# A change to a kernel

A Trainium2 kernel in Tile. Each change is traced through the code before it is run; then its result is given, and at the end why.

## The inputs

From the reference program:

~~~python
D_MODEL = 1024
BATCH = 1
SEQ = 512
DEPTH = 2
N_MIXERS = 2
N_A = (DEPTH + 1) // 2
N_B = DEPTH // 2
D_RNN = D_MODEL
LRU_BLOCKS = 16
LRU_BW = D_RNN // LRU_BLOCKS
LRU_CONV = 4
LRU_C = 8.0
RWKV_N = 64
RWKV_H = D_MODEL // RWKV_N
R_DECAY = 64
R_AAA = 64
R_GATE = 160
GN_EPS = 64e-5
D_FF = 3 * D_MODEL
FFN_CONV = 3
RMS_EPS = 1e-6
kernel_name = 'hybrid_rglru_rwkv7_convffn'
_drawn_inputs = setup_inputs
def setup_inputs(seed: int = 0) -> dict:
    key = jax.random.key(seed)
    ks = iter(jax.random.split(key, 48))
    f32 = jnp.float32
    nrm = lambda shape, scale: jax.random.normal(next(ks), shape, f32) * scale
    uni = lambda shape, lo, hi: jax.random.uniform(next(ks), shape, f32, lo, hi)
    d = D_MODEL
    u_a = uni((N_A, D_RNN), 0.9, 0.999)
    a_init = u_a ** (1.0 / LRU_C)
    return {
        'x': nrm((BATCH, SEQ, d), 1.0),
        'lru_norm': 1.0 + nrm((N_A, d), 0.02),
        'lru_w_in': nrm((N_A, d, 2 * D_RNN), d ** -0.5),
        'lru_b_in': nrm((N_A, 2 * D_RNN), 0.01),
        'lru_conv_w': nrm((N_A, LRU_CONV, D_RNN), LRU_CONV ** -0.5),
        'lru_conv_b': nrm((N_A, D_RNN), 0.01),
        'lru_gate_w': nrm((N_A, 2, LRU_BLOCKS, LRU_BW, LRU_BW), LRU_BW ** -0.5),
        'lru_gate_b': nrm((N_A, 2, LRU_BLOCKS, LRU_BW), 0.01),
        'lru_lambda': jnp.log(a_init) - jnp.log1p(-a_init),
        'lru_w_out': nrm((N_A, D_RNN, d), D_RNN ** -0.5),
        'lru_b_out': nrm((N_A, d), 0.01),
        'rwkv_norm': 1.0 + nrm((N_B, d), 0.02),
        'rwkv_mix': uni((N_B, 6, d), 0.0, 1.0),
        'rwkv_w_rkv': nrm((N_B, 3, d, d), d ** -0.5),
        'rwkv_w0': uni((N_B, d), -5.0, -1.0),
        'rwkv_w1': nrm((N_B, d, R_DECAY), d ** -0.5),
        'rwkv_w2': nrm((N_B, R_DECAY, d), 0.1 * R_DECAY ** -0.5),
        'rwkv_a0': nrm((N_B, d), 0.1),
        'rwkv_a1': nrm((N_B, d, R_AAA), d ** -0.5),
        'rwkv_a2': nrm((N_B, R_AAA, d), 0.1 * R_AAA ** -0.5),
        'rwkv_g1': nrm((N_B, d, R_GATE), d ** -0.5),
        'rwkv_g2': nrm((N_B, R_GATE, d), R_GATE ** -0.5),
        'rwkv_k_k': 0.85 + nrm((N_B, d), 0.05),
        'rwkv_k_a': 1.0 + nrm((N_B, d), 0.05),
        'rwkv_r_k': nrm((N_B, RWKV_H, RWKV_N), 0.1),
        'rwkv_ln_w': 1.0 + nrm((N_B, d), 0.02),
        'rwkv_ln_b': nrm((N_B, d), 0.01),
        'rwkv_w_out': nrm((N_B, d, d), d ** -0.5),
        'ffn_norm': 1.0 + nrm((DEPTH, d), 0.02),
        'ffn_w_up': nrm((DEPTH, d, 2 * D_FF), d ** -0.5),
        'ffn_conv_w': nrm((DEPTH, FFN_CONV, D_FF), FFN_CONV ** -0.5),
        'ffn_conv_b': nrm((DEPTH, D_FF), 0.01),
        'ffn_w_down': nrm((DEPTH, D_FF, d), D_FF ** -0.5),
        'final_norm': 1.0 + nrm((d,), 0.02),
    }
def setup_inputs(seed=0):
    import zlib
    import numpy as np
    out = dict(_drawn_inputs(seed))
    spreads = {}
    factors = {'lru_norm': 3.71,
     'lru_gate_b': 8.0,
     'lru_b_out': 16.467,
     'rwkv_norm': 3.418,
     'rwkv_w1': 8.0,
     'rwkv_w2': 8.0,
     'rwkv_a0': 2.97,
     'rwkv_a1': 3.14,
     'rwkv_a2': 3.123,
     'rwkv_k_k': 3.48,
     'rwkv_ln_w': 50.344,
     'rwkv_ln_b': 64.0,
     'ffn_conv_b': 28.751,
     'final_norm': 8.036,
     'ffn_norm': 8.0}
    for name, (base, spread) in spreads.items():
        noise = np.random.default_rng([zlib.crc32(name.encode()), seed]).standard_normal(out[name].shape)
        drawn = base * np.exp(spread * noise) if base else spread * noise
        out[name] = __import__('jax').numpy.asarray(drawn.astype(out[name].dtype))
    for name, factor in factors.items():
        out[name] = (out[name] * factor).astype(out[name].dtype)
    return out
~~~

## The kernel

This version passes the check below. Parts that the changes do not touch are left out, as marked.

~~~python
from contextlib import ExitStack
import concourse.bass as bass
import concourse.tile as tile
from concourse import mybir
from concourse.masks import make_identity
F32 = mybir.dt.float32
F32R = mybir.dt.float32r
AF = mybir.ActivationFunctionType
ALU = mybir.AluOpType
AX = mybir.AxisListType
PSUM = bass.MemoryType.PSUM
DRAM = bass.MemoryType.DRAM
P = 128
D = 1024
T = 512
KB = D // P
DFF = 3072
FB = DFF // P
C = 64
NC = T // C
EPS = 1e-6
# ... lines 22 to 27 stand in the diff
     ("rwkv_norm", 8), ("rwkv_w0", 8), ("rwkv_a0", 8), ("rwkv_k_k", 8)],
    [("rwkv_mix", 48), ("rwkv_k_a", 8), ("rwkv_r_k", 8), ("rwkv_ln_w", 8),
     ("rwkv_ln_b", 8), ("ffn_norm", 16)],
    [("ffn_conv_w0", 72), ("ffn_conv_b0", 24)],
# ... lines 32 to 39 stand in the diff
        xh, xl = x
        nc.tensor.matmul(ps, wh, xh, start=start, stop=False)
        nc.tensor.matmul(ps, wh, xl, start=False, stop=False)
        nc.tensor.matmul(ps, wl, xh, start=False, stop=stop)
    def push(self, task, lane=0):
        self.tasks[lane].append(task)
    def background(self, n, lane=0):
        tasks = self.tasks[lane]
        self.due[lane] += n
        while self.due[lane] >= 1:
            self.due[lane] -= 1
            while tasks and next(tasks[0], None) is None:
                tasks.pop(0)
    def drain(self):
        for lane, tasks in enumerate(self.tasks):
            while tasks:
                self.background(1, lane)
    def bank(self, name="ps"):
        return self.psum.tile([P, 512], F32, tag="bank", name=name, bufs=8)
    def b4(self, dt, shape, name):
        return self.xsp.tile([P] + list(shape), dt, tag="b4", name=name, bufs=N4)
    def pair(self, name):
        t = self.b4(F32R, (2, T), name)
        return t[:, 0], t[:, 1]
    def split(self, src, hi, lo, dve=False):
        (self.nc.vector.tensor_copy if dve else self.nc.scalar.copy)(hi, src)
        self.nc.vector.tensor_tensor(lo, src, hi.bitcast(F32), ALU.subtract)
    def plan_weights(self):
        I = self.I
        plan = []
        def add(w, r0, c0, k=2):
            plan.append((w[r0 : r0 + k * P, c0 : c0 + D // k].rearrange("(k p) c -> p k c", p=P), k))
        def full(w, groups, rows=8):
# ... lines 73 to 132 left out
    def project_gen(self, xs, evac, nob=4, kb=8, kc=2, join=2):
        pss = [self.bank(f"acc{o}") for o in range(nob)]
        n = kb // kc
        for cs in [[c] for c in range(n - join)] + [list(range(max(n - join, 0), n))]:
            ws = [self.next_weights() for _ in cs]
            for o in range(nob):
                for c, (wh, wl) in zip(cs, ws):
                    for k in range(kc):
# ... lines 141 to 143 left out
                        if k % 2:
                            if kk == kb - 1:
                                evac(o, pss[o])
                            last = o == nob - 1 and k == kc - 1 and c == cs[-1]
                            half = len(cs) == 2 and 2 * o + 2 == nob and k == kc - 1 and c == cs[-1]
                            yield c + 1 if last else c if half else 0
    def project(self, *args, after=None, rate=2, rate1=0, **kw):
        for c in self.project_gen(*args, **kw):
            self.background(rate)
            self.background(rate1, 1)
            if c and after:
                after(c - 1)
    def setup(self):
        self.tasks, self.due = ([], [], []), [0, 0, 0]
        nc, tc, ctx = self.nc, self.tc, self.ctx
        self.const = ctx.enter_context(tc.tile_pool(name="const", bufs=1))
        self.psum = ctx.enter_context(tc.tile_pool(name="psum", bufs=1, space=PSUM))
        self.xsp = ctx.enter_context(tc.tile_pool(name="xsp", bufs=1))
        dram = ctx.enter_context(tc.tile_pool(name="dram", bufs=1, space=DRAM))
        self.xd = dram.tile([P, KB, T], F32, name="xd")
        self.tgd = dram.tile([160, T], F32, name="tgd")
        c = self.const
        self.x = c.tile([P, KB, T], F32, name="x")
        self.ident = c.tile([P, P], F32, name="ident")
        make_identity(nc, self.ident)
        self.inv_d = c.tile([P, 1], F32, name="inv_d")
        nc.vector.memset(self.inv_d, 1.0 / D)
        half = lambda i: slice(i * 64, i * 64 + 64)
        self.masks = ms = [c.tile([P, 2, C], F32, name=f"mask{q}") for q in range(2)]
        for q in range(2):
            nc.gpsimd.memset(ms[q], 1.0)
            for e in range(2):
                for z in range(2):
# ... lines 177 to 183 stand in the diff
            r = 0
            for name, n in group:
                self.col[name] = g * P + r
                r += n
    def load_params(self):
        nc, I = self.nc, self.I
        raw = self.xsp.tile([P, 4, P], F32, tag="sq", name="pvraw", bufs=3)
        nc.vector.memset(raw, 0.0)
        for g, group in enumerate(PARAMS):
            r = 0
            for name, n in group:
                if name.startswith("ffn_conv"):
                    src = I[name[:-1]][int(name[-1])]
                else:
                    src = I[name]
                dims = " ".join("abcde"[: len(src.shape)])
# ... lines 200 to 203 left out
    def params_group(self, g):
        ps = self.bank("pvps")
        self.nc.tensor.transpose(ps[:, :P], self.pvraw[:, g, :], self.ident)
        self.nc.vector.tensor_copy(self.pv[:, g * P : (g + 1) * P], ps[:, :P])
    def params_rest(self):
# ... lines 209 to 212 left out
        self.om = self.const.tile([P, 48], F32, name="om")
        self.oka = self.const.tile([P, 8], F32, name="oka")
        self.nkk = self.const.tile([P, 8], F32, name="nkk")
# ... lines 216 to 223 left out
        self.sqacc = self.xsp.tile([P, T], F32, tag="sq", name="sqacc", bufs=3)
    def norm_block(self, cb, gain, room=None):
        nc = self.nc
        xb = self.x[:, cb, :]
        hi, lo = room or self.pair(f"xs{cb}")
        nc.scalar.mul(hi, xb, gain)
        nc.vector.scalar_tensor_tensor(lo, xb, gain, hi.bitcast(F32), ALU.mult, ALU.subtract)
        if cb == 0:
            nc.scalar.activation(self.sqacc, xb, AF.Square)
        else:
            sq = self.xsp.tile([P, T], F32, tag="sq", name="sq", bufs=3)
            nc.scalar.activation(sq, xb, AF.Square)
            nc.vector.tensor_tensor(self.sqacc, self.sqacc, sq, ALU.add)
        return hi, lo
    def norm_end(self):
        nc = self.nc
        ps = self.bank("ssq")
        for b in range(4):
            nc.tensor.matmul(ps[:, b : b + 1], self.sqacc[:, b * P : (b + 1) * P], self.inv_d, start=True, stop=True)
        ms = self.xsp.tile([P, 4], F32, tag="ms", name="ms", bufs=2)
        nc.vector.tensor_scalar(ms, ps[:, :4], EPS, None, ALU.add)
        return self.inverse_root(ms)
    def inverse_root(self, ms):
        nc = self.nc
        rs = self.xsp.tile([P, 4], F32, tag="rs", name="rs", bufs=2)
        nc.gpsimd.tensor_tensor(rs, ms, self.mhalf.to_broadcast([P, 4]), ALU.pow)
        pb = self.bank("rbc")
        for b in range(4):
            nc.tensor.matmul(pb[:, b * P : (b + 1) * P], rs[:, b : b + 1].to_broadcast([P, P]), self.ident, start=True, stop=True)
        rb = self.xsp.tile([P, T], F32, tag="sq", name="rb", bufs=3)
        nc.scalar.copy(rb, pb)
        return rb
    def load_x(self):
        nc = self.nc
# ... lines 258 to 270 stand in the diff
        self.ssq = self.const.tile([P, 4, 4], F32, name="ssq4")
        xs = []
        def block(cb):
            ps = self.bank("xT")
            for b in range(4):
                nc.tensor.transpose(ps[:, b * P : (b + 1) * P], xin[cb // 2][:, b, cb % 2 * P : cb % 2 * P + P], self.ident)
            hi, lo = self.pair(f"xs{cb}")
# ... lines 278 to 284 stand in the diff
                self.tc.keep_in_program_order(nc.scalar.activation(sq, xin[i][:, b, :], AF.Square, accum_out=self.ssq[:, b, i : i + 1]))
        return xs, block, squares
    def lru(self):
        nc, tc, I = self.nc, self.tc, self.I
        xs, block, squares = self.load_x()
        with tc.tile_pool(name="lru", bufs=1) as pool:
            def t(tag, bufs, dt=F32, n=T):
                return pool.tile([P, n], dt, tag=tag, name=tag, bufs=bufs)
            for cb in range(2):
                block(cb)
            self.weights_split(1)
            for cb in range(2, 4):
                block(cb)
# ... lines 298 to 301 left out
            def gate_weights():
# ... lines 303 to 307 left out
                nc.vector.reciprocal(s, s)
# ... lines 309 to 331 left out
                for g in range(2):
                    graws.append(self.b4(F32, (8, P), "graw"))
                    nc.gpsimd.memset(graws[g], 0.0)
                    for e in range(2):
                        src = I["lru_gate_w"][0, g].rearrange("(b e) c d -> e c b d", e=2)[e]
# ... lines 337 to 341 left out
            st, us, rbs = {}, {}, []
            def first(c):
                if c < 2:
                    block(4 + 2 * c)
# ... lines 346 to 352 stand in the diff
                    ms = self.xsp.tile([P, 4], F32, tag="ms", name="ms", bufs=2)
                    nc.vector.tensor_reduce(ms, self.ssq, AX.X, ALU.add)
                    nc.vector.tensor_scalar(ms, ms, 1.0 / D, EPS, ALU.mult, ALU.add)
                    rbs.append(self.inverse_root(ms))
            def take(b, ps):
                u = us[b] = t("u", 4, n=T + 3)
                nc.vector.tensor_copy(u[:, 0:3], nb[:, b : b + 1].to_broadcast([P, 3]))
                nc.vector.tensor_tensor(u[:, 3:], ps, rbs[0], ALU.mult)
            def gates(b):
                u = us.pop(b)
# ... lines 363 to 371 left out
                pr, pi = self.bank("pr"), self.bank("pi")
                self.mm3(pr, (gh[:, 0, b, :], gl[:, 0, b, :]), (xh, xl), True, True)
# ... lines 374 to 377 left out
                nc.scalar.activation(r, pr, AF.Sigmoid, bias=self.vec("lru_gate_b", b))
# ... lines 379 to 397 left out
            def branch(b, ps):
                yn[b] = t("yn", 4)
                nc.vector.tensor_tensor(yn[b], ps, rbs[0], ALU.mult)
            def gated(bs):
# ... lines 402 to 404 left out
                for b in bs:
# ... lines 406 to 410 left out
                        ox = pool.tile([P, 2, T], F32R, tag="out", name="out", bufs=4)
                        oh, ol = ox[:, 0], ox[:, 1]
                    self.split(hs, oh, ol)
# ... lines 414 to 425 stand in the diff
            def fin(b, ps):
                xb = self.x[:, b, :]
                nc.vector.scalar_tensor_tensor(xb, ps, self.vec("lru_b_out", b), xb, ALU.add, ALU.add)
                xs2[b] = self.norm_block(b, self.vec("ffn_norm", b))
            for g in range(2):
                self.project(outs, lambda o, ps: fin(g * 4 + o, ps))
        return xs2
    def ffn(self, l, xs, finish, after=None):
        nc, tc = self.nc, self.tc
        last = l == 1
        with tc.tile_pool(name=f"ffn{l}", bufs=1) as pool:
# ... lines 437 to 443 left out
            if last:
                xtok = pool.tile([P, 4, D], F32, name="xtok")
            def by_tokens():
                for b in range(4):
                    for h in range(2):
                        ps = self.bank("xtk")
                        for j in range(4):
                            nc.tensor.transpose(ps[:, j * P : (j + 1) * P], self.x[:, h * 4 + j, b * P : (b + 1) * P], self.ident)
                        nc.scalar.copy(xtok[:, b, h * 512 : (h + 1) * 512], ps)
# ... lines 453 to 530 left out
    def lora_weights(self):
        nc, I = self.nc, self.I
        self.lora = {}
        def rows(name):
# ... lines 535 to 570 left out
    def rwkv(self):
        nc, tc = self.nc, self.tc
        x = self.x
        with tc.tile_pool(name="rbig", bufs=1) as big:
            PC = big.tile([P, KB, NC], F32, name="PC")
            selk = big.tile([P, KB, 8], F32, name="selk")
# ... lines 577 to 579 left out
            with tc.tile_pool(name="rl", bufs=1) as pool:
                AR, BK = ([again(f"{part}{i}", 4, 4, 4 * C) for i in range(2)] for part in ("AR", "BK"))
                mk, mr = self.rwkv_lora_k(pool, AR, BK, early)
            LTs = {}
            with tc.tile_pool(name="rk", bufs=1) as pool:
                mv = self.rwkv_krv(pool, mk, mr, AR, BK, PC, selk, LTs)
            with tc.tile_pool(name="rch", bufs=1) as pool:
                return self.rwkv_chunks(pool, mv, AR, BK, PC, selk, LTs, again)
    def mix(self, i, cb, at=None, late=False, dve=False):
        nc, h = self.nc, self.x
        mt = self.xsp.tile([P, T], F32, tag="sq", name="mt", bufs=3)
# ... lines 591 to 602 left out
        for cb in range(len(out), KB):
# ... lines 604 to 609 left out
    def outer(t, b):
        return t[b // 4][:, b % 4].rearrange("p c (q t) -> p c q t", t=C)[:, :, 0::3, :]
    @staticmethod
    def bytok(t):
        return t.rearrange("p (c q t) -> p c q t", q=2, t=C)
    def rwkv_lora(self, xs):
# ... lines 616 to 619 left out
        ps = {}
        self.mk, rbs = [], []
        def first(*keys):
# ... lines 623 to 638 left out
        rb = rbs[0]
        self.first = ps, rb
    def rwkv_lora_k(self, pool, AR, BK, early):
        nc, I = self.nc, self.I
        (ps, rb), mk = self.first, self.mk
# ... lines 644 to 674 left out
        def second():
# ... lines 676 to 680 left out
            for name, r in (("w2", 0), ("a2", 64)):
                raw = self.b4(F32, (D,), "l2raw")
                nc.sync.dma_start(raw[0:64, :], I["rwkv_" + name][0])
                nc.sync.dma_start(raw[64:128, :], I["rwkv_" + name][0])
                hi, lo = self.b4(F32R, (D,), "l2h"), self.b4(F32R, (D,), "l2l")
                nc.scalar.copy(hi, raw)
                nc.vector.tensor_tensor(lo[r : r + 64, :], raw[r : r + 64, :], hi[r : r + 64, :].bitcast(F32), ALU.subtract)
# ... lines 688 to 691 left out
            for b in range(KB):
                s = slice(b * P, (b + 1) * P)
                ps = self.bank("l2w")
# ... lines 695 to 699 left out
                for c in range(4):
                    nc.vector.tensor_tensor_scan(AR[b // 4][:, b % 4, c, C : 3 * C], kp, sg[:, c * P : (c + 1) * P], 0.0, ALU.mult, ALU.add)
                ps = self.bank("l2a")
                nc.tensor.matmul(ps, ws[1][0][:, s], ta, start=True, stop=False)
                nc.tensor.matmul(ps, ws[1][1][64:128, s], ta[64:128, :], start=False, stop=True)
                nc.scalar.activation(self.inner(BK, b), self.bytok(ps), AF.Sigmoid, bias=self.vec("rwkv_a0", b))
                yield 1
        self.push(second())
        mr = []
        def rest():
            for cb in range(4):
                v = early[cb // 2]
                mr.append(self.mix(0, cb, (v[:, cb % 2, 0], v[:, cb % 2, 1])))
# ... lines 713 to 742 stand in the diff
        bytok = self.bytok
        def prepare(g):
            ssq = self.bank("ssq")
            for j in range(4):
# ... lines 747 to 749 left out
                Lc, rr, a, ko = self.inner(AR, b), self.outer(AR, b), self.inner(BK, b), self.outer(BK, b)
                sq, pinv, fac, kp = t("tmp", 2), t("pinv", 2), t("fac", 1), t("kp", 1)
                nc.scalar.activation(bytok(pinv), Lc, AF.Exp, scale=DECAY_C)
                nc.scalar.activation(bytok(sq), ko, AF.Square, scale=self.vec("rwkv_k_k", b))
                if g == 0:
                    nc.vector.tensor_scalar(bytok(fac), a, self.vec("rwkv_k_a", b), self.oka[:, b : b + 1], ALU.mult, ALU.add)
                else:
# ... lines 757 to 763 stand in the diff
                (nc.scalar.copy if g else nc.vector.tensor_copy)(rr, pp[:, :, :, 1:])
                nc.vector.tensor_tensor(Lc, ko, pp[:, :, :, 0:C], ALU.mult)
                nc.vector.tensor_tensor(ko, bytok(kp), bytok(fac), ALU.mult)
                nc.scalar.copy(PC[:, b, :], pad[:, :, C])
                yield 1
            ss = t("tmp", 2)[0:8]
            nc.scalar.copy(ss, ssq[0:8])
            yield 1
# ... lines 772 to 793 stand in the diff
            rr = self.outer(AR, b)
            nc.vector.tensor_tensor(rr, bytok(ps), rr, ALU.mult)
        def trail(i, out, first):
            gen = self.mixes(i, out)
# ... lines 798 to 808 stand in the diff
    def project_tokens(self, xs, evac):
        nc = self.nc
        pss = [self.bank(f"acc{o}").rearrange("p (e n) -> p e n", e=2) for o in range(2)]
        for c in range(2):
            wh, wl = self.next_weights()
            for b in range(4):
                s = slice(b * P, (b + 1) * P)
                ps = pss[b // 2][:, b % 2, :]
                for k in range(4):
                    kk = c * 4 + k
                    hh, hl = xs[kk]
# ... lines 820 to 826 left out
    def solve(self, H, AR, BK, LTs):
        nc = self.nc
        half = lambda i: slice(i * 64, i * 64 + 64)
        O = self.b4(F32, (32, 32), "O")
        if H:
            v = self.big.tile([P, 2, 32, 32], F32, tag="LT1", name="DA", bufs=1)
            D0, A = v[:, 0], v[:, 1]
        else:
            D0 = self.b4(F32, (32, 32), "D0")
        by = lambda t, c, h: t.rearrange("p (c i h) t -> p c i h t", c=4, h=2)[:, c : c + 2, :, h, :]
        for c in range(0, 4, 2):
            for h in range(2):
                pv = self.bank("aab").rearrange("p (c i t) -> p c i t", c=2, t=C)
# ... lines 840 to 852 left out
        if not H:
            A = self.b4(F32, (32, 32), "A")
# ... lines 855 to 868 left out
        xn = self.b4(F32, (32, 32), "XN")
        nc.vector.transpose(xn.rearrange("p u s -> p s u"), X.rearrange("p t s -> p s t"))
        yield 1
        for q in range(2):
            hi = slice(q * 64 + 32, q * 64 + 64)
            nc.scalar.copy(LT[hi, :, 32:64], LT[hi, :, 0:32])
            nc.gpsimd.memset(LT[hi, :, 0:32], 0.0)
        yield 1
        m1 = self.b4(F32, (32, 32), "M1")
        for q in range(2):
            lo, hi = slice(q * 64, q * 64 + 32), slice(q * 64 + 32, q * 64 + 64)
            for g in range(2):
                us = slice(g * 16, g * 16 + 16)
                pv = self.bank("m1p").rearrange("p (u s) -> p u s", s=32)
                for u in range(16):
                    nc.tensor.matmul(pv[hi, u, :], O[lo, g * 16 + u, :], xn[lo, g * 16 + u, :], start=True, stop=True,
                                     tile_position=(q * 64, q * 64 + 32))
                nc.scalar.copy(m1[hi, us, :], pv[hi])
                yield 1
        for q in range(2):
            lo, hi = slice(q * 64, q * 64 + 32), slice(q * 64 + 32, q * 64 + 64)
            for g in range(2):
                us = slice(g * 16, g * 16 + 16)
                pv = self.bank("ltp").rearrange("p (u s) -> p u s", s=32)
                for u in range(16):
                    nc.tensor.matmul(pv[lo, u, :], m1[hi, g * 16 + u, :], LT[hi, g * 16 + u, 32:64], start=True, stop=True,
                                     tile_position=(q * 64 + 32, q * 64))
                nc.scalar.copy(LT[lo, us, 32:64], pv[lo])
                yield 1
    def rwkv_chunks(self, pool, mv, AR, BK, PC, selk, LTs, again):
# ... lines 899 to 907 stand in the diff
        bons = [pool.tile([P, 4, 8], F32, name=f"bon{i}") for i in range(2)]
        def tokens(g):
            n = g * 256
            return self.project_tokens(mv, lambda e, ps: nc.scalar.copy(V[:, 2 * e : 2 * e + 2, n : n + 256], ps))
        def load_lnw(H):
            t = pool.tile([P, 8, C], F32, tag="lnw", name="lnw", bufs=1)
            nc.sync.dma_start(t.rearrange("p b i -> p (b i)"), I["rwkv_ln_w"][0, H * 512 : H * 512 + 512].unsqueeze(0).to_broadcast([P, 512]))
            lnws.append(t)
        def where(n):
# ... lines 917 to 997 stand in the diff
            wide = lambda ap: ap.unsqueeze(2).to_broadcast([P, 8, C])
            sm = lambda name: self.xsp.tile([P, 8, C], F32, tag="sq", name=name, bufs=3)
            mu, var = (pool.tile([P, 8], F32, tag=k, name=k, bufs=2) for k in ("mu", "var"))
            nc.vector.tensor_reduce(mu, y, AX.X, ALU.add)
            nc.vector.scalar_tensor_tensor(y, wide(mu), -1.0 / C, y, ALU.mult, ALU.add)
            sq = sm("ysq")
            nc.scalar.activation(sq, y, AF.Square)
            vv = V[:, c2, H * 512 : H * 512 + 512].rearrange("p (b i) -> p b i", i=C)
            bv = sm("bv")
            nc.gpsimd.tensor_tensor(bv, vv, wide(bons[H][:, c2, :]), ALU.mult)
            nc.vector.tensor_reduce(var, sq, AX.X, ALU.add)
            nc.vector.tensor_scalar(var, var, 1.0 / C, GN_EPS, ALU.mult, ALU.add)
            nc.gpsimd.tensor_tensor(mu, var, self.mhalf.to_broadcast([P, 8]), ALU.pow)
            yield 1
            nc.vector.tensor_tensor(y, y, wide(mu), ALU.mult)
            nc.vector.tensor_tensor(y, y, lnws[H], ALU.mult)
            nc.vector.tensor_tensor(y, y, bv, ALU.add)
            yield 1
            pz = self.bank("pz")
            for i in range(4):
                nc.tensor.transpose(pz[:, i * P : (i + 1) * P], ytok[H, c2][:, i, :], self.ident)
            for i in range(4):
                b = H * 4 + i
                nc.scalar.activation(V[:, c2, b * P : (b + 1) * P], pz[:, i * P : (i + 1) * P], AF.Identity, bias=self.vec("rwkv_ln_b", b))
            yield 1
        y = self.x.rearrange("p k t -> p (k t)").rearrange("p (c b t) -> p b c t", c=4, b=KB)
        xr = AR[0].rearrange("p b c w -> p (b c w)").rearrange("p (k t) -> p k t", t=T)
        ys, yv, g2 = {}, [], []
        def bonus(H):
            pn = self.bank("bon")
            for i in range(4):
                b = H * 4 + i
                pr = self.xsp.tile([P, T], F32, tag="sq", name="pr", bufs=3)
# ... lines 1031 to 1033 left out
            bt = self.xsp.tile([P, T], F32, tag="sq", name="bt", bufs=3)
            nc.scalar.copy(bt[0:8, :], pn[0:8, :])
            yield 1
            pt = self.bank("bont")
# ... lines 1038 to 1041 left out
        def gate_weights():
            tg, tg2, w, w2 = (self.b4(F32, (n,), "g2raw") for n in (T, T, D, D))
# ... lines 1044 to 1064 left out
        def gate_mm(b):
            tgs, ts, (ah, al), (bh, bl) = g2
            s = slice(b * P, (b + 1) * P)
            ps = self.bank("pgt")
            self.mm3(ps, (ah[:, s], al[:, s]), tgs, True, False)
            nc.tensor.matmul(ps, bh[0:64, s], ts, start=False, stop=False)
            nc.tensor.matmul(ps, bl[0:32, s], ts[0:32, :], start=False, stop=True)
            return ps
        def gate_mul(b, ps):
            yb = self.xsp.tile([P, T], F32, tag="sq", name="yg", bufs=3)
            nc.vector.tensor_tensor(yb.rearrange("p (c t) -> p c t", c=4), y[:, b], ps.rearrange("p (c t) -> p c t", c=4), ALU.mult)
            if b % 4 == 0:
                yv.append(again(f"BK{b // 4}", 4, 2, T, dt=F32R))
            ys[b] = yv[-1][:, b % 4, 0], yv[-1][:, b % 4, 1]
            self.split(yb, *ys[b])
        def first_half():
# ... lines 1081 to 1084 left out
            xs = [ys[b] for b in range(4)]
            def ev(b, ps):
                nc.vector.tensor_tensor(xr[:, b, :], xr[:, b, :], ps, ALU.add)
            for g in range(4):
                yield from self.project_gen(xs, lambda o, ps: ev(g * 2 + o, ps), 2, 4, 4)
        N = 2 * NC
        load_lnw(0)
        for g in range(2):
# ... lines 1093 to 1100 stand in the diff
                    prep_s(0, 1)
        prep_t(0)
# ... lines 1103 to 1122 stand in the diff
            if tails:
                for _ in tails.pop():
                    pass
            if n % 2:
                t = tail(n // NC, n % NC // 2)
# ... lines 1128 to 1130 left out
            if n == NC:
                self.push(first_half(), 1)
        gp = [gate_mm(b) for b in range(4, 8)]
        self.background(6, 1)
        for _ in tails.pop():
# ... lines 1136 to 1140 left out
        xs = {}
        def fin(b, ps):
            nc.vector.tensor_tensor(self.x[:, b, :], xr[:, b, :], ps, ALU.add)
            xs[b] = self.norm_block(b, self.vec("ffn_norm", 8 + b))
        yb = [ys[4 + b] for b in range(4)]
# ... lines 1146 to 1156 stand in the diff
            if b < 4:
                w = t("hid", 12, F32R, 2 * T)
                room = w[:, 0:T], w[:, T:]
            else:
                tag, n = (("ge", 5), ("ge", 5), ("cv", 2), ("un", 2))[b - 4]
# ... lines 1162 to 1168 stand in the diff
                fgs.append(pool.tile([P, D], F32, name="fg"))
                nc.gpsimd.dma_start(fgs[0], self.I["final_norm"].unsqueeze(0).to_broadcast([P, D]))
                fgs.append(pool.tile([P, 4, 4], F32, name="fss"))
            fg, ss = fgs[0], fgs[1][:, b]
            half = lambda t, i: t[:, i * 512 : (i + 1) * 512]
            sq = self.xsp.tile([P, T], F32, tag="sq", name="fsq", bufs=3)
            nc.scalar.activation(sq, half(xt, g), AF.Square, accum_out=ss[:, g : g + 1])
            if g == 0:
                return
            nc.vector.tensor_tensor(ss[:, 2:3], ss[:, 0:1], ss[:, 1:2], ALU.add)
            nc.vector.tensor_scalar(ss[:, 2:3], ss[:, 2:3], 1.0 / D, EPS, ALU.mult, ALU.add)
            nc.gpsimd.tensor_tensor(ss[:, 3:4], ss[:, 2:3], self.mhalf, ALU.pow)
            for i in range(2):
# ... lines 1182 to 1190 stand in the diff
        "rwkv_w_out", "ffn_norm", "ffn_w_up", "ffn_conv_w", "ffn_conv_b", "ffn_w_down", "final_norm"]
def kernel(**inputs):
    import numpy as _np
    import concourse.bacc as _bacc
# ... lines 1195 to 1201 left out
    out = nc.dram_tensor("out_0_dram", (1, T, D), F32, kind="ExternalOutput").ap()
    with tile.TileContext(nc) as tc:
        hybrid_kernel(tc, aps, out)
    r = _run(nc, [arrays], core_ids=[0])
    return r.results[0]["out_0_dram"]
~~~

## The check

Each version is built for the chip and then run in the instruction-level simulator with its race detector on. The run must end, and the outputs must be finite and agree with the reference within bounds. A version can fail by a data race, a semaphore race, a deadlock, NaN or inf, wrong values, a read of memory that it has not written, or a refusal by the build. The simulator fills memory that was never written with NaN and refuses most reads of bytes that still belong to an earlier tile. Tile gives a tile its slot at its first write; tiles of one tag take their slots in the order in which the code first writes them, while other ready work may be reordered; a deadlock over slots is found when the kernel is built.

## Change 1, to the kernel above

~~~diff
--- before.py
+++ after.py
@@ -22,6 +22,8 @@
 GN_EPS = 64e-5
 DECAY_C = 0.6065306597126334
 N4 = 21
+PRM = {'l1': 1.5, 'l2': 1.6, 't0': 4, 'kb': 1.4, 'ra': 1.2, 'ra1': 1.2, 't1': 2, 'rb': 1.2, 'rb1': 1.4, 'v0': 0.6, 'v2': 1, 'w0': 1, 'w1': 0.8, 'w2': 1, 'A00': 1, 'A01': 1, 'A02': 1, 'A10': 1, 'A11': 1, 'A12': 1.5, 'A20': 1.5, 'A21': 1.5, 'A22': 1.5, 'B00': 1, 'B01': 1, 'B02': 1, 'B10': 1, 'B11': 0, 'B12': 1, 'ka': 2}
+WARM = 14
 PARAMS = [
     [("lru_b_in", 16), ("lru_conv_w", 32), ("lru_conv_b", 8),
      ("lru_gate_b", 16), ("lru_lambda", 8), ("lru_b_out", 8),
@@ -32,8 +34,8 @@
     [("ffn_conv_w1", 72), ("ffn_conv_b1", 24)],
 ]
 class Kernel:
-    def __init__(self, ctx, tc, I, out):
-        self.ctx, self.tc, self.nc, self.I, self.out = ctx, tc, tc.nc, I, out
+    def __init__(self, ctx, tc, I, out, upto=None):
+        self.ctx, self.tc, self.nc, self.I, self.out, self.upto = ctx, tc, tc.nc, I, out, upto
     def mm3(self, ps, w, x, start, stop):
         nc = self.nc
         wh, wl = w
@@ -177,7 +179,7 @@
                     m = ms[q][half(e), z, :]
                     nc.gpsimd.affine_select(m, m, [[1, C]], ALU.is_gt if z != q else ALU.is_ge, 0.0, base=0, channel_multiplier=-1)
         self.mhalf = c.tile([P, 1], F32, name="mhalf")
-        nc.vector.memset(self.mhalf, -0.5)
+        nc.scalar.mul(self.mhalf, self.inv_d, -0.5 * D)
         self.pv = c.tile([P, 4 * P], F32, name="pv")
         self.col = {}
         for g, group in enumerate(PARAMS):
@@ -258,13 +260,16 @@
         x = self.I["x"][0].rearrange("(b p) d -> p b d", p=P)
         xin = [self.b4(F32, (4, 256), f"xin{i}") for i in range(4)]
         ln = self.const.tile([P, 8], F32, name="ln")
-        lnr = self.const.tile([8, P], F32, name="lnr")
+        lnr = self.xsp.tile([P, T], F32, tag="sq", name="lnr", bufs=3)[0:8, 0:P]
         nc.sync.dma_start(lnr, self.I["lru_norm"].rearrange("a (r p) -> (a r) p", p=P))
         for i in range(4):
             nc.sync.dma_start(xin[i], x[:, :, i * 256 : (i + 1) * 256])
             if i < 3:
                 self.weights_load(i + 1)
         self.load_params()
+        ps = self.bank("warm")
+        for i in range(WARM):
+            nc.tensor.transpose(ps[:, i % 4 * P : i % 4 * P + P], self.ident, self.ident)
         ps = self.bank("lnps")
         nc.tensor.transpose(ps[:, :8], lnr, self.ident[0:8, 0:8])
         nc.vector.tensor_copy(ln, ps[:, :8])
@@ -278,7 +283,7 @@
             nc.scalar.mul(hi, ps, ln[:, cb : cb + 1])
             nc.vector.scalar_tensor_tensor(lo, ps, ln[:, cb : cb + 1], hi.bitcast(F32), ALU.mult, ALU.subtract)
             xs.append((hi, lo))
-            nc.vector.tensor_copy(self.x[:, cb, :], ps)
+            (nc.scalar.copy if cb < 4 else nc.vector.tensor_copy)(self.x[:, cb, :], ps)
         def squares(i):
             for b in range(4):
                 sq = self.xsp.tile([P, 256], F32, tag="sq", name="sqin", bufs=3)
@@ -346,7 +351,7 @@
                     block(5 + 2 * c)
                     squares(2 * c)
                     squares(2 * c + 1)
-                    if c == 0:
+                    if c == 1:
                         self.params_group(0)
                         self.push(gate_weights())
                 elif c == 2:
@@ -414,12 +419,12 @@
                     outs[b] = (oh, ol)
                     yield 1
             for g in range(2):
-                self.project(xs, lambda o, ps: take(g * 4 + o, ps), after=None if g else first, rate=1.5 if g else 1, join=2 if g else 1)
+                self.project(xs, lambda o, ps: take(g * 4 + o, ps), after=None if g else first, rate=PRM["l1"] if g else 1, join=2 if g else 1)
                 for b in range(4):
                     self.push(gates(g * 4 + b))
                 self.push(recur(range(g * 4, g * 4 + 4)))
             for g in range(2):
-                self.project(xs, lambda o, ps: branch(g * 4 + o, ps), rate=1.6)
+                self.project(xs, lambda o, ps: branch(g * 4 + o, ps), rate=PRM["l2"])
                 self.push(gated(range(g * 4, g * 4 + 4)))
             xs2 = {}
             self.norm_begin()
@@ -713,30 +718,31 @@
                 yield 1
         self.push(rest())
         self.push(gate())
-        self.project(mk, lambda o, ps: nc.scalar.copy(self.outer(BK, o), self.bytok(ps)))
+        self.project(mk, lambda o, ps: nc.scalar.copy(self.outer(BK, o), self.bytok(ps)), rate=PRM["ka"])
         self.drain()
         return mk, mr
     def rwkv_krv(self, pool, mk, mr, AR, BK, PC, selk, LTs):
         nc = self.nc
         def t(tag, bufs):
             return pool.tile([P, T], F32, tag=tag, name=tag, bufs=bufs)
-        sel = pool.tile([P, 4, 8], F32, name="sel")
-        nkk = pool.tile([P, KB, 8], F32, name="nkk")
-        for m in (sel, selk, nkk):
+        sel = pool.tile([P, 4, 40], F32, name="sel")
+        n8 = pool.tile([P, 4, 40], F32, name="n8")
+        for m in (sel, selk, n8):
             nc.gpsimd.memset(m, 0.0)
         for e in range(2):
             hb = slice(e * 64, e * 64 + 64)
             for b in range(4):
-                nc.gpsimd.memset(sel[hb, b, 2 * b + e : 2 * b + e + 1], 1.0)
+                for part in (0, 32):
+                    c = part + 2 * b + e
+                    nc.gpsimd.memset(sel[hb, b, c : c + 1], 1.0)
             for b in range(KB):
                 c = 2 * (b % 4) + e
                 nc.gpsimd.tensor_copy(selk[hb, b, c : c + 1], self.vec("rwkv_r_k", b)[hb])
-                nc.gpsimd.tensor_copy(nkk[hb, b, c : c + 1], self.nkk[hb, b : b + 1])
-        back = self.b4(F32, (KB, P), "back")
-        for b in range(KB):
-            psb = self.bank("back")
-            nc.tensor.transpose(psb[0:8, 0:P], nkk[:, b, :], self.ident)
-            nc.scalar.copy(back[0:8, b, :], psb[0:8, 0:P])
+        psb = self.bank("back")
+        for j in range(4):
+            nc.tensor.transpose(psb[0:40, j * P : (j + 1) * P], sel[:, j, :], self.ident)
+        back = self.b4(F32R, (4 * P,), "back")[0:40]
+        nc.scalar.copy(back, psb[0:40, :])
         ppads = [pool.tile([P, NC, C + 1], F32, name=f"ppad{i}") for i in range(2)]
         for pp in ppads:
             nc.vector.memset(pp[:, :, 0:1], 1.0)
@@ -757,7 +763,7 @@
                     nc.scalar.activation(bytok(fac), a, AF.Identity, bias=self.oka[:, b : b + 1], scale=self.vec("rwkv_k_a", b))
                 nc.scalar.activation(pp[:, :, :, 1:], Lc, AF.Exp, scale=-DECAY_C)
                 yield 1
-                nc.tensor.matmul(ssq[0:8, :], sel[:, j, :], sq, start=j == 0, stop=j == 3)
+                nc.tensor.matmul(ssq[0:8, :], sel[:, j, 0:8], sq, start=j == 0, stop=j == 3)
                 nc.vector.tensor_tensor(bytok(kp), ko, bytok(pinv), ALU.mult)
                 nc.vector.scalar_tensor_tensor(a, a, self.vec("rwkv_k_k", b), bytok(kp), ALU.mult, ALU.mult)
                 yield 1
@@ -772,22 +778,24 @@
             pt = self.bank("sst")
             for c in range(4):
                 nc.tensor.transpose(pt[:, c * 8 : c * 8 + 8], ss[:, c * P : (c + 1) * P], self.ident[0:8, 0:8])
-            n8 = pool.tile([P, 32], F32, tag="n8", name="n8", bufs=1)
-            nc.vector.tensor_scalar(n8, pt[:, 0:32], 1e-24, None, ALU.max)
-            nc.vector.reciprocal(n8, n8)
+            pv = pt[:, 0:32].rearrange("p (c h) -> p c h", h=8)
+            nc.vector.tensor_scalar(n8[:, :, 0:8], pv, 1e-24, None, ALU.max)
+            for part in (32, 0):
+                nc.vector.reciprocal(n8[:, :, part : part + 8], n8[:, :, 0:8])
             yield 1
             pr = self.bank("rec")
             for c in range(4):
-                nc.tensor.transpose(pr[0:8, c * P : (c + 1) * P], n8[:, c * 8 : c * 8 + 8], self.ident)
-            rec = self.b4(F32, (T,), "rec")[0:8]
-            nc.scalar.copy(rec, pr[0:8])
+                nc.tensor.transpose(pr[0:40, c * P : (c + 1) * P], n8[:, c, :], self.ident)
+            rec = self.b4(F32R, (T,), "rec")[0:40]
+            nc.scalar.copy(rec, pr[0:40])
+            nc.vector.tensor_tensor(rec[32:40], pr[32:40], rec[32:40].bitcast(F32), ALU.subtract)
             yield 1
             for j in range(4):
                 b = g * 4 + j
                 Lc = self.inner(AR, b)
                 pb = self.bank("knb")
-                nc.tensor.matmul(pb, back[0:8, b, :], rec, start=True, stop=True)
-                nc.vector.tensor_tensor(Lc, Lc, bytok(pb), ALU.mult)
+                nc.tensor.matmul(pb, back[:, j * P : (j + 1) * P], rec, start=True, stop=True)
+                nc.vector.scalar_tensor_tensor(Lc, Lc, self.nkk[:, b : b + 1], bytok(pb), ALU.mult, ALU.mult)
                 if j % 2:
                     yield 1
         def ev_r(b, ps):
@@ -798,11 +806,11 @@
             return lambda c: [next(gen, None) for _ in range(first if c == 0 else 2)]
         self.push(prepare(0))
         mv = []
-        self.project(mk, lambda o, ps: nc.scalar.copy(self.outer(BK, 4 + o), bytok(ps)), after=trail(0, mr, 4), rate=1.4)
+        self.project(mk, lambda o, ps: nc.scalar.copy(self.outer(BK, 4 + o), bytok(ps)), after=trail(0, mr, PRM["t0"]), rate=PRM["kb"])
         self.push(prepare(1))
         self.push(self.solve(0, AR, BK, LTs), 1)
-        self.project(mr, lambda o, ps: ev_r(o, ps), rate=1.2, rate1=1.2)
-        self.project(mr, lambda o, ps: ev_r(4 + o, ps), after=trail(2, mv, 2), rate=1.2, rate1=1.4)
+        self.project(mr, lambda o, ps: ev_r(o, ps), rate=PRM["ra"], rate1=PRM["ra1"])
+        self.project(mr, lambda o, ps: ev_r(4 + o, ps), after=trail(2, mv, PRM["t1"]), rate=PRM["rb"], rate1=PRM["rb1"])
         self.tasks[0].extend(self.tasks[1])
         self.tasks[1].clear()
         return mv
@@ -899,9 +907,13 @@
         nc, I = self.nc, self.I
         V = self.x.rearrange("p k t -> p (k t)").rearrange("p (c n) -> p c n", c=4)
         half = lambda i: slice(i * 64, i * 64 + 64)
-        states = [pool.tile([P, 4, P], F32, name=f"state{i}") for i in range(2)]
-        for s in states:
-            nc.gpsimd.memset(s, 0.0)
+        svs = [pool.tile([P, 4, 2, C], F32, name=f"sv{i}") for i in range(2)]
+        br = pool.tile([P, 2, 4, C], F32, name="br")
+        e1 = pool.tile([P, 4, 2, C], F32, name="e1")
+        decay = pool.tile([P, KB, 2, NC], F32, name="decay")
+        for h in range(2):
+            for e in range(2):
+                nc.scalar.copy(decay[half(e), :, h, :], PC[half(h)])
         lnws = []
         four = lambda ps: ps.rearrange("p (i t) -> p i t", t=P)
         sets, ytok = {}, {}
@@ -917,81 +929,86 @@
             H, c = n // NC, n % NC
             return H, c, c // 2, c % 2
         def prep_begin(n):
-            M, tu = self.b4(F32, (2, 4, P), "M"), self.b4(F32, (2, 4, P), "tu")
-            sets[n] = (M, tu[:, 0], tu[:, 1])
+            W, tu = self.b4(F32, (2, 4, P), "W"), self.b4(F32, (2, 4, P), "tu")
+            sets[n] = (W, tu[:, 0], tu[:, 1])
+            H, c, c2, q = where(n)
+            if c == 0:
+                nc.gpsimd.memset(svs[n % 2][half(1 - q)], 0.0)
+            for h in range(2):
+                nc.scalar.copy(W[half(1 - q), h], AR[H][half(h), :, c2, q * P : (q + 1) * P])
         def prep_s(n, h):
             H, c, c2, q = where(n)
-            M = sets[n][0]
+            W = sets[n][0]
             ch = slice(q * P, (q + 1) * P)
+            kh, bh, rc = half(q), half(1 - q), half(q)
             ps = four(self.bank("s"))
             for i in range(4):
                 nc.tensor.matmul(ps[:, i, :], BK[H][half(h), i, c2, ch], AR[H][half(h), i, c2, ch], start=True, stop=True,
                                  tile_position=(h * 64, 0))
             mask = self.masks[q].rearrange("p z t -> p (z t)").unsqueeze(1).to_broadcast([P, 4, P])
-            nc.vector.tensor_tensor(M[:, h], ps, mask, ALU.mult)
+            nc.vector.tensor_tensor(W[kh, h], ps[kh], mask[kh], ALU.mult)
+            nc.vector.tensor_tensor(br[bh, h], ps[bh, :, rc], mask[bh, :, rc], ALU.mult)
         def prep_t(n):
             H, c, c2, q = where(n)
-            M, tok, uv = sets[n]
+            W, tok, uv = sets[n]
             ch = slice(q * P, (q + 1) * P)
             pt = four(self.bank("tr"))
             for i in range(4):
                 nc.tensor.transpose(pt[:, i, :], BK[H][:, i, c2, ch], self.ident)
             nc.scalar.copy(tok, pt)
-            nc.scalar.copy(uv[half(q)], V[half(q), c2, H * 512 : H * 512 + 512].rearrange("p (i t) -> p i t", t=P))
+            v = V[half(q), c2, H * 512 : H * 512 + 512].rearrange("p (i t) -> p i t", t=P)
+            nc.scalar.copy(uv[half(q)], v)
+            nc.scalar.copy(svs[n % 2][half(q)].rearrange("p i h t -> p i (h t)"), v)
         def fill(i):
             for lane in range(3):
                 self.background(self.fills[lane][i], lane)
         def step(n):
             H, c, c2, q = where(n)
-            ch = slice(q * P, (q + 1) * P)
-            M, tok, uv = sets.pop(n)
+            W, tok, uv = sets.pop(n)
             kh, bh = half(q), half(1 - q)
-            S, Sn = states[c % 2], states[1 - c % 2]
+            sv = svs[n % 2]
             more = n + 1 < 2 * NC
-            pe = four(self.bank("pe"))
-            for i in range(4):
-                for h in range(2):
-                    nc.tensor.matmul(pe[:, i, half(h)], M[kh, h, i, :], uv[kh, i, half(h)], start=i + h == 0,
-                                     stop=c == 0 and i + h == 4, tile_position=(q * 64, 0))
-            if c:
-                for i in range(4):
-                    nc.tensor.matmul(pe[:, i, :], AR[H][:, i, c2, ch], S[:, i, :], start=False, stop=i == 3)
-            e1 = pool.tile([P, 4, P], F32, tag="e1", name="e1", bufs=2)
-            nc.scalar.copy(e1, pe)
+            heads = [(i, h) for i in range(4) for h in range(2)]
+            by_head = lambda ps: ps.rearrange("p (i h t) -> p i h t", h=2, t=C)
+            def both(ps, z, last):
+                for i, h in heads:
+                    nc.tensor.matmul(ps[half(z), i, h], W[:, h, i, half(z)], sv[:, i, h], start=i + h == 0,
+                                     stop=last and i + h == 4, tile_position=(0, z * 64))
+            pe = by_head(self.bank("pe"))
+            both(pe, 1 - q, True)
+            nc.scalar.copy(e1[bh], pe[bh])
             if more:
                 prep_begin(n + 1)
                 prep_s(n + 1, 0)
             fill(0)
-            pu = four(self.bank("pu"))
-            for i in range(4):
-                for h in range(2):
-                    nc.tensor.matmul(pu[bh, i, half(h)], LTs[H][bh, c2 * 8 + i * 2 + h, :], e1[bh, i, half(h)], start=True, stop=True,
-                                     tile_position=(64 - q * 64, 64 - q * 64))
-            nc.scalar.copy(uv[bh], pu[bh])
+            pu = by_head(self.bank("pu"))
+            for i, h in heads:
+                nc.tensor.matmul(pu[bh, i, h], LTs[H][bh, c2 * 8 + i * 2 + h, :], e1[bh, i, h], start=True, stop=True,
+                                 tile_position=(64 - q * 64, 64 - q * 64))
+            nc.scalar.copy(uv[bh], pu[bh].rearrange("p i h t -> p i (h t)"))
+            py = by_head(self.bank("py"))
+            both(py, q, False)
             if more:
                 prep_s(n + 1, 1)
                 prep_t(n + 1)
             fill(1)
             if c < NC - 1:
-                pd = four(self.bank("pd"))
-                for i in range(4):
-                    nc.tensor.matmul(pd[:, i, :], tok[:, i, :], uv[:, i, :], start=True, stop=True)
-                for h in range(2):
-                    s, p = Sn[half(h), :, half(h)], pd[half(h), :, half(h)]
-                    w = PC[half(h), H * 4 : H * 4 + 4, c : c + 1].to_broadcast([64, 4, C])
-                    if c:
-                        nc.vector.tensor_tensor(s, p, S[half(h), :, half(h)], ALU.add)
-                        nc.vector.tensor_tensor(s, s, w, ALU.mult)
-                    else:
-                        nc.vector.tensor_tensor(s, p, w, ALU.mult)
-            py = four(self.bank("py"))
-            for i in range(4):
-                for h in range(2):
-                    nc.tensor.matmul(py[kh, i, half(h)], M[bh, h, i, q * 64 : q * 64 + 64], uv[bh, i, half(h)], start=True, stop=True,
-                                     tile_position=(64 - q * 64, q * 64))
+                pd = by_head(self.bank("pd"))
+                for i, h in heads:
+                    nc.tensor.matmul(pd[bh, i, h], tok[:, i, half(h)], uv[:, i, half(h)], start=True, stop=True, tile_position=(0, 64 - q * 64))
+                Sn = svs[1 - n % 2][kh]
+                w = decay[:, H * 4 : H * 4 + 4, :, c : c + 1].to_broadcast([P, 4, 2, C])
+                if c:
+                    nc.vector.tensor_tensor(Sn, pd[bh], sv[bh], ALU.add)
+                    nc.vector.tensor_tensor(Sn, Sn, w[kh], ALU.mult)
+                else:
+                    nc.vector.tensor_tensor(Sn, pd[bh], w[bh], ALU.mult)
+            for i, h in heads:
+                nc.tensor.matmul(py[kh, i, h], br[bh, h, i], uv[bh, i, half(h)], start=False, stop=i + h == 4,
+                                 tile_position=(64 - q * 64, q * 64))
             if q == 0:
                 ytok[H, c2] = pool.tile([P, 4, P], F32, tag="ytok", name="ytok", bufs=3)
-            nc.vector.tensor_tensor(ytok[H, c2][kh], py[kh], e1[kh], ALU.add)
+            nc.scalar.copy(ytok[H, c2][kh], py[kh].rearrange("p i h t -> p i (h t)"))
             fill(2)
         def tail(H, c2):
             y = ytok[H, c2].rearrange("p b (h i) -> p (b h) i", h=2)
@@ -1093,8 +1110,8 @@
             if g:
                 self.push(self.solve(1, AR, BK, LTs), 2)
             for i, _ in enumerate(tokens(g)):
-                self.background(0.6)
-                self.background(1, 2)
+                self.background(PRM["v0"])
+                self.background(PRM["v2"], 2)
                 if g == 0 and i == 8:
                     prep_begin(0)
                     prep_s(0, 0)
@@ -1103,20 +1120,20 @@
         for g in range(2, 4):
             self.push(tokens(g), 1)
         while self.tasks[0]:
-            self.background(1)
-            self.background(0.8, 1)
-            self.background(1, 2)
+            self.background(PRM["w0"])
+            self.background(PRM["w1"], 1)
+            self.background(PRM["w2"], 2)
         self.push(bonus(0))
         self.push(bonus(1))
         self.push(gate_weights())
-        self.fills = (1, 1, 1), (1, 1, 1.5), (1.5, 1.5, 1.5)
+        self.fills = tuple(tuple(PRM[f'A{i}{j}'] for j in range(3)) for i in range(3))
         tails = []
         for n in range(N):
             while n == NC - 1 and self.tasks[1]:
                 self.background(1, 1)
             if n == NC:
                 self.drain()
-                self.fills = (1, 1, 1), (1, 0, 1), (0, 0, 0)
+                self.fills = tuple(tuple(PRM[f'B{i}{j}'] for j in range(3)) for i in range(2)) + ((0, 0, 0),)
             if n == NC + 1:
                 load_lnw(1)
             step(n)
@@ -1146,11 +1163,15 @@
         for g in range(4):
             self.project(yb, lambda o, ps: fin(g * 2 + o, ps), 2, 4, 4)
         return xs
+    def dump(self):
+        self.nc.sync.dma_start(self.out, self.x)
     def run(self):
         nc = self.nc
         self.setup()
         self.plan_weights()
         xs = self.lru()
+        if self.upto == "lru":
+            return self.dump()
         hs = []
         def spill(b, t):
             nc.sync.dma_start(self.xd[:, b, :], self.x[:, b, :])
@@ -1162,7 +1183,11 @@
                 room = t(tag, n, F32R), t(tag, n, F32R)
             hs.append(self.norm_block(b, self.vec("rwkv_norm", b), room))
         self.ffn(0, xs, spill, lambda: self.rwkv_lora(hs))
+        if self.upto == "ffn0":
+            return self.dump()
         xs = self.rwkv()
+        if self.upto == "rwkv":
+            return self.dump()
         fgs = []
         def finish(b, g, xt, pool):
             if not fgs:
@@ -1182,9 +1207,9 @@
                 nc.vector.scalar_tensor_tensor(half(xt, i), half(xt, i), ss[:, 3:4], half(fg, i), ALU.mult, ALU.mult)
                 (nc.scalar if i else nc.sync).dma_start(half(self.out[0, b * P : (b + 1) * P, :], i), half(xt, i))
         self.ffn(1, xs, finish)
-def hybrid_kernel(tc, I, out):
+def hybrid_kernel(tc, I, out, upto=None):
     with ExitStack() as ctx:
-        Kernel(ctx, tc, I, out).run()
+        Kernel(ctx, tc, I, out, upto).run()
 _INS = ["x", "lru_norm", "lru_w_in", "lru_b_in", "lru_conv_w", "lru_conv_b", "lru_gate_w", "lru_gate_b", "lru_lambda",
         "lru_w_out", "lru_b_out", "rwkv_norm", "rwkv_mix", "rwkv_w_rkv", "rwkv_w0", "rwkv_w1", "rwkv_w2", "rwkv_a0",
         "rwkv_a1", "rwkv_a2", "rwkv_g1", "rwkv_g2", "rwkv_k_k", "rwkv_k_a", "rwkv_r_k", "rwkv_ln_w", "rwkv_ln_b",
~~~

### Trace

1. Hunks in order.
 - Constants `PRM`, `WARM`, and an `upto` argument.
 - `mhalf` becomes a ScalarE multiple of `inv_d`.
 - `lnr` moves from `const` to xsp tag "sq" (3 slots). 14 warm transposes go into one "bank" tile.
 - The `self.x` copy for cb<4 moves to ScalarE. `params_group(0)` is called and `gate_weights` is pushed at c==1.
 - Rates come from `PRM`.
 - krv: `sel` and `n8` are [P,4,40], `nkk` goes, `back` and `rec` are F32R with 40 rows, and Lc is scaled through `self.nkk`.
 - chunks: `svs`, `br`, `e1` and `decay` replace `states` and the rotating `e1`. `M` becomes `W`. `py` accumulates across the step.
 - `dump` exits.

2. Constants. l1=1.5, l2=1.6, kb=1.4, ra=ra1=rb=1.2, rb1=1.4, t0=4, t1=2, v0=0.6, v2=1, w=(1,0.8,1). The A rows give (1,1,1),(1,1,1.5),(1.5,1.5,1.5); the B rows give (1,1,1),(1,0,1), plus zeros. `ka`=2 equals the default `rate=2`. `upto` stays None, so no dump runs. Equal to before.

3. `mhalf`: 1/1024 × (-512) = -0.5 exactly. `inv_d` is memset earlier in `setup`. Closed.

4. `lnr` in "sq". Could it starve the tag? The first writes are lnr (DMA), pvraw (memset), then the squares tiles. lnr's only reader, `nc.tensor.transpose(ps[:, :8], lnr, ...)`, precedes every squares tile in code and waits on none of them. pvraw holds one slot and two remain. The DMA writes [0:8,0:128], exactly what is read. Closed.

5. Warm transposes read `ident`, made in `setup`. The four column blocks are overwritten in turn and never read, and PE writes land in issue order. Nothing depends on the values, and the tile frees after its last write. Closed.

6. `params_group(0)` at c==1. Does anyone read group 0, or what `gate_weights` makes, too early? In the g=0 projection join=1, so the chunks are 0,1,2,3 with four yields each, and `after(c)` follows each chunk. The first `take(0)` runs in chunk 3, at kk==7. The push now follows chunk 1, so chunk 2 gives four background steps before `take(0)`, where there were eight. `take` reads `nb` and `rbs[0]`. `rbs` is filled at c==2, in time. Where `nb` is written lies in lines left out. The transpose into `pv` itself still precedes the generator. This stays an open risk.

7. `sel` and `back`. For b=3, e=1 the ones lie in columns 7 and 39, on partitions 64..127. Transposing gives psb[0:40, j*128..], four blocks filling 512 columns, one bank. All 40 rows are defined because `sel` was memset. `back` holds only 0 and 1, exact in F32R. The ssq matmul uses `sel[:, j, 0:8]`, the former content.

8. `n8`. Memset zero, then columns 0:8 hold max(ss,1e-24). The loop `for part in (32, 0)` writes 32:40 from the raw value first, then inverts 0:8 in place. The reverse order would give the raw value back in 32:40; this order does not. For g=1 columns 8:32 and 40-wide padding remain zero.

9. `rec`. pr[0:40] gets rows 0:8 = 1/s, 8:32 = 0, 32:40 = 1/s. The ScalarE copy rounds all to F32R; VectorE then writes pr-rec on 32:40. Start partition 32 for both inputs, with only one of them in PSUM. The matmul over 40 rows sums high and low parts through the two ones in `back`, giving 1/s at close to full precision. Both operands are F32R and written as such. Then `Lc * nkk * pb` replaces the factor formerly inside `back`. The algebra is the same.

10. Is `decay` read from PC before PC is final? `prepare` yields 3×4+1+1+1+2 = 17 in the printed lines. Lane 0 gets 16×1.4 = 22 steps, then 2×16×1.2 = 38 for `prepare(1)`. Both finish before `rwkv_chunks`. The loop fills both partition halves: decay[half(e), :, h, :] = PC[half(h)], [64,8,8] each. Closed.

11. Algebra of W. The outer blocks 0 and 3 are r (AR) and k (BK); the inner blocks 1 and 2 are the removal vectors. For q=0 the k rows are partitions 0:64 and the r columns 0:64; for q=1 both are 64:128. W[kh] holds masked k rows, W[bh, h] holds AR of head h with its channels moved to bh. sv[kh] is v, sv[bh] the state. So a 128-row matmul yields scores·v + AR·S, which was previously two matmuls. Columns half(1-q) go to pe[bh], columns half(q) to py[kh]. Tile positions (0, z*64) match the output start half(z).

12. Flags. In `both`, start is true only at i+h==0, i.e. (0,0); i+h==4 only at (3,1). The first clears the bits of that bank on the two written quadrants; the other seven find them clear and overwrite. The PSUM page of the Trainium skill states this idiom. The later `br` matmuls have start=False on the same columns and quadrants, so they add. No start falls in py's bank in between, since other banks are separate live tiles.

13. `br` and `e1` are single tiles. Step 0 (q=0) reads br[64:128] at the end, while `prep_s(1, ·)`, traced earlier, writes br[bh] with q=1, thus [0:64]. Step 7 (q=1) reads [0:64] and `prep_s(8)` writes [64:128]. Parity alternates over all 16 steps, 7→8 included. `e1[bh]` likewise alternates and is read by `pu` in the same step. Closed.

14. `svs`. Step 0 reads svs[0]: [64:128] from the memset, [0:64] from `prep_t(0)`. It writes svs[1][0:64] as state, and `prep_t(1)` writes svs[1][64:128]. Step 1 has bh = [0:64]: correct. Middle, step 7: c=7 writes no state; `prep_begin(8)` zeroes svs[0][64:128], last read in step 6. Last, step 15: `more` false, no update. Every partition of sv and W is written before a 128-row matmul.

15. State update: pd[bh] at (0, 64-q*64), tok[:, i, half(h)] against uv of that head: [64 k, 64 v]. Add pd[bh]+sv[bh] to Sn on kh, then scale by w[kh], the decay for chunk c. Two-SBUF inputs share a quadrant start; `pd` is the only PSUM input. For c=0 the zero state is rightly omitted. `ytok` takes py alone, since py now includes what `e1[kh]` gave.

16. Row tiles in py's bank: rows 0:128 first, then 64 rows that lie inside them. These tiles overlap in the array, so they are not the disjoint concurrent row tiles the skill warns of, and queue order holds.

17. Could `py`, held across `fill(1)`, exhaust 8 banks? Live at worst: py, two token or projection accumulators, a bonus bank, one or two for solve, one transient: about seven. None of those consumers waits on py's end except through the step itself. The held count fits, though the omitted generators are not fully countable.

18. Space. rch: svs 4096 + br 2048 + e1 2048 + decay 512 = 8704 bytes against 4096 + 4096 = 8192, plus 512, offset by `lnr` leaving `const` (512). rk: 640+640 against 128+256+128, plus 768, net 256. The total cannot be formed; growth is small.

19. Weighing: the chunk rewrite closes in algebra, parity and flags. The riskiest new access is the single `br` written for n+1 before step n reads it, closed by `bh = half(1 - q)` alternating. What remains is the later `gate_weights` push against `nb`, and small space growth, both resting on unseen lines. The forecast is a pass.

Verdict before the run: it passes the check (chance of passing: 80 in 100).

### Result

The version passed the check.

## Why change 1 passed

A near version failed with a data race:

~~~text
PsumBankConflict: PSUM bank conflict (core 0): PE WRITE(py_6073) and the earlier PE WRITE(py_6073) both use PSUM bank 2, partitions 0-31, and nothing orders them: the earlier instruction is PE instruction #3489 and engine PE is only synchronized with PE instructions through #3481. PSUM collision: two Tensor Engine matmuls from different row tiles (stationary operands at SBUF partitions 0 and 64, tiling mode 64x64) write the same PSUM bank quadrant (partitions 0-63 and 0-63) without ordering. The PE array runs different row tiles of one tiling mode concurrently; on trn2 this is NRT error 1004 (PSUM_COLLISION) at 4 or more fp32 columns per matmul and silently wrong sums at 1-2 columns.
[cut]
~~~

From that version to this one:

~~~diff
--- before.py
+++ after.py
@@ -933,7 +933,8 @@
             sets[n] = (W, tu[:, 0], tu[:, 1])
             H, c, c2, q = where(n)
-            if c:
-                for h in range(2):
-                    nc.scalar.copy(W[half(1 - q), h], AR[H][half(h), :, c2, q * P : (q + 1) * P])
+            if c == 0:
+                nc.gpsimd.memset(svs[n % 2][half(1 - q)], 0.0)
+            for h in range(2):
+                nc.scalar.copy(W[half(1 - q), h], AR[H][half(h), :, c2, q * P : (q + 1) * P])
         def prep_s(n, h):
             H, c, c2, q = where(n)
@@ -968,12 +969,10 @@
             sv = svs[n % 2]
             more = n + 1 < 2 * NC
-            rows = slice(0, P) if c else kh
-            row = 0 if c else q * 64
             heads = [(i, h) for i in range(4) for h in range(2)]
             by_head = lambda ps: ps.rearrange("p (i h t) -> p i h t", h=2, t=C)
             def both(ps, z, last):
                 for i, h in heads:
-                    nc.tensor.matmul(ps[half(z), i, h], W[rows, h, i, half(z)], sv[rows, i, h], start=i + h == 0,
-                                     stop=last and i + h == 4, tile_position=(row, z * 64))
+                    nc.tensor.matmul(ps[half(z), i, h], W[:, h, i, half(z)], sv[:, i, h], start=i + h == 0,
+                                     stop=last and i + h == 4, tile_position=(0, z * 64))
             pe = by_head(self.bank("pe"))
             both(pe, 1 - q, True)
~~~

The weak place is `py`'s bank, which now takes two matmul families with nothing but queue order between them: `both(py, q, False)`, then the `br` matmuls at `tile_position=(64 - q * 64, q * 64)`.

In the near version a head's first chunk (c == 0, n = 0 and n = 8, both q = 0) used `rows = kh` and `row = q * 64`. Its first family was therefore a 64x64 tile at row 0, and the `br` family a 64x64 tile at row 64, both writing partitions 0-63 of one bank. The message names exactly that: stationary operands at 0 and 64, mode 64x64, `py_6073` against itself. Each matmul writes 64 columns, so on trn2 this is the error-1004 case by the message.

The passing version always multiplies `W[:, h, i, half(z)]` by `sv[:, i, h]` at `(0, z * 64)`. All 128 rows are used, so the `br` tile lies inside the earlier one and is not another row tile of the same mode. The unconditional copy into `W` and the `memset` of `svs` supply defined bytes and a zero state for those rows.

The deciding rule is in the message and, for different row tiles, the Trainium skill's PSUM page. That a 128-row tile and a 64-row tile inside it are safe on a chip was not run. The original kernel gave `py` one family only and added `e1[kh]` on VectorE.

The trace in hindsight. The forecast was right. Step 16 decided it: it compared the 128 rows with the 64 inside them. Step 14 supplied the zeroed state that lets chunk 0 use all rows. 

Step 19 ranked `br` as the riskiest access; the near run points to `py`'s bank instead. Step 6 left `nb` open and step 17 estimated about seven banks from generators partly left out. Step 18 could form no total. The pass settles all three for the build and simulator: values agreed, no slot deadlock, the space sufficed. Step 16's "queue order holds" for overlapping tiles of different modes was an inference, and remains so for a chip.

To carry over. When a second group of matmuls is made to accumulate in a PSUM bank, compare row start and tiling mode of every pair of writers for each branch, the first iteration included. Shrinking a contraction to the rows that matter can turn an overlapping tile into a concurrent row tile.
